# A change to a kernel

A Trainium2 kernel in Tile. Each change is traced through the code before it is run; then its result is given, and at the end why.

## The inputs

From the reference program:

~~~python
D_MODEL = 1024
BATCH = 1
SEQ = 2048
DEPTH = 1
CTX_LEN = 256
GRID_W = 64
D_MIX = D_MODEL
HEAD_DIM = 64
D_POOL = D_MIX // 4
D_RWKV = (D_MIX - D_POOL) // 2
D_HGRN = D_MIX - D_POOL - D_RWKV
POOL_WINDOWS = (2, 4, 8, 16)
N_POOL_GROUPS = len(POOL_WINDOWS)
POOL_GROUP = D_POOL // N_POOL_GROUPS
H_RWKV = D_RWKV // HEAD_DIM
H_HGRN = D_HGRN // HEAD_DIM
LORA_W = 64
LORA_A = 64
N_DIR = 2
HGRN_CHUNK = 32
D_RWKV_IN = 3 * D_RWKV + N_DIR * (LORA_W + LORA_A)
D_IN = D_POOL + D_RWKV_IN + 2 * D_HGRN + N_DIR * D_HGRN + D_MIX
ALPHA = float((2 * DEPTH) ** 0.25)
BETA = float((8 * DEPTH) ** -0.25)
LN_EPS = 1e-5
GN_EPS = 64e-5
RMS_EPS = 1e-6
kernel_name = "hybrid_pool_rwkv7_hgrn2_flow_block"
_drawn_inputs = setup_inputs
def setup_inputs(seed: int = 0) -> dict:
    key = jax.random.key(seed)
    ks = jax.random.split(key, 24)
    f32 = jnp.float32
    def nrm(k, shape, scale):
        return scale * jax.random.normal(k, shape, f32)
    return {
        "x": nrm(ks[0], (BATCH, SEQ, D_MODEL), 1.0),
        "c": nrm(ks[1], (BATCH, D_MODEL), 1.0),
        "ctx": nrm(ks[2], (BATCH, CTX_LEN, D_MODEL), 1.0),
        "c_ctx": nrm(ks[3], (D_MODEL,), 1.0),
        "mod_w": nrm(ks[4], (DEPTH, D_MODEL, 3 * D_MODEL), D_MODEL ** -0.5),
        "mod_b": nrm(ks[5], (DEPTH, 3 * D_MODEL), 0.02),
        "w_in": nrm(ks[6], (DEPTH, D_MODEL, D_IN), D_MODEL ** -0.5),
        "rwkv_shift": jnp.array([0.25, 0.5, 0.25], f32)[None, :, None] + nrm(ks[7], (DEPTH, 3, D_RWKV_IN), 0.05),
        "pool_w": nrm(ks[8], (DEPTH, N_POOL_GROUPS, POOL_GROUP, POOL_GROUP), POOL_GROUP ** -0.5),
        "pool_scale": 1.0 + nrm(ks[9], (DEPTH, D_POOL), 0.1),
        "rwkv_w0": jax.random.uniform(ks[10], (DEPTH, N_DIR, D_RWKV), f32, minval=-5.0, maxval=-0.5),
        "rwkv_w_up": nrm(ks[11], (DEPTH, N_DIR, LORA_W, D_RWKV), 0.5 * LORA_W ** -0.5),
        "rwkv_a0": nrm(ks[12], (DEPTH, N_DIR, D_RWKV), 0.1),
        "rwkv_a_up": nrm(ks[13], (DEPTH, N_DIR, LORA_A, D_RWKV), LORA_A ** -0.5),
        "rwkv_k_k": 0.85 + nrm(ks[14], (DEPTH, D_RWKV), 0.05),
        "rwkv_k_a": 1.0 + nrm(ks[15], (DEPTH, D_RWKV), 0.05),
        "rwkv_r_k": nrm(ks[16], (DEPTH, N_DIR, H_RWKV, HEAD_DIM), 0.1),
        "rwkv_gn_g": 1.0 + nrm(ks[17], (DEPTH, D_RWKV), 0.05),
        "rwkv_gn_b": nrm(ks[18], (DEPTH, D_RWKV), 0.02),
        "hgrn_lb_logits": nrm(ks[19], (N_DIR, DEPTH, D_HGRN), 0.5),
        "hgrn_norm_g": 1.0 + nrm(ks[20], (DEPTH, D_HGRN), 0.05),
        "w_out": nrm(ks[21], (DEPTH, D_MIX, D_MODEL), BETA * D_MIX ** -0.5),
        "ln_g": 1.0 + nrm(ks[22], (DEPTH, D_MODEL), 0.05),
        "ln_b": nrm(ks[23], (DEPTH, D_MODEL), 0.02),
    }
def setup_inputs(seed=0):
    import zlib
    import numpy as np
    out = dict(_drawn_inputs(seed))
    spreads = {}
    factors = {'ctx': 3.867,
     'c_ctx': 3.811,
     'mod_b': 3.877,
     'pool_scale': 4.506,
     'rwkv_w_up': 3.446,
     'rwkv_a0': 8.0,
     'rwkv_gn_g': 7.823,
     'rwkv_gn_b': 38.52,
     'hgrn_norm_g': 7.361,
     'ln_b': 2.913}
    for name, (base, spread) in spreads.items():
        noise = np.random.default_rng([zlib.crc32(name.encode()), seed]).standard_normal(out[name].shape)
        drawn = base * np.exp(spread * noise) if base else spread * noise
        out[name] = jnp.asarray(drawn.astype(out[name].dtype))
    for name, factor in factors.items():
        out[name] = (out[name] * factor).astype(out[name].dtype)
    return out
~~~

## The kernel

This version passes the check below. Parts that the changes do not touch are left out, as marked.

~~~python
import math
from contextlib import ExitStack
from itertools import chain
import numpy as np
import concourse.bass as bass
import concourse.tile as tile
from concourse import mybir
from concourse._compat import with_exitstack
F32 = mybir.dt.float32
F32R = mybir.dt.float32r
I32 = mybir.dt.int32
AF = mybir.ActivationFunctionType
ALU = mybir.AluOpType
AX = mybir.AxisListType
PSUM = bass.MemoryType.PSUM
DRAM = bass.MemoryType.DRAM
P = 128
D = 1024
KB = 8
T = 2048
TCTX = 256
NT = T + TCTX
NTB = NT // P
NPR = 3
CH = 64
NCH = NT // CH
# ... lines 27 to 44 stand in the diff
ROWP = PADL + GRID + PADR
ALPHA = float(2 ** 0.25)
DEC = -math.exp(-0.5)
LN_EPS, GN_EPS, RMS_EPS, KK_EPS = 1e-5, 64e-5, 1e-6, 1e-12
LEVELS = (1, 2, 4, 8, 16, 32)
B_POOL, B_R, B_K, B_V, B_XW, B_XA, B_Q, B_I, B_Z, B_G = 0, 2, 5, 8, 11, 12, 13, 16, 19, 25
WITH_CTX = range(B_I, B_G)
# ... lines 52 to 57 left out
C_ID = _cols(P)
# ... lines 59 to 64 left out
C_LVL = [[_cols(CH // 2) for _ in LEVELS] for _ in range(2)]
N_RES = _off
# ... lines 67 to 83 left out
def constants():
# ... lines 85 to 93 left out
    for b in range(2):
        for h in range(2):
            w = (2, 4, 8, 16)[2 * b + h]
            left, right = w // 2, w - 1 - w // 2
# ... lines 98 to 107 left out
        for li, b in enumerate(LEVELS):
# ... lines 109 to 114 left out
def hybrid_block(ctx: ExitStack, tc: tile.TileContext, x, ctxt, mod_w, w_in, w_up, a_up, pool_w,
                 w_out, rows, prm_d, cst_d, out, dbg=None):
    nc = tc.nc
    V, S, G, PE, SP = nc.vector, nc.scalar, nc.gpsimd, nc.tensor, nc.sync
    cpool = ctx.enter_context(tc.tile_pool(name="const", bufs=1))
    dram = ctx.enter_context(tc.tile_pool(name="scr", bufs=1, space=DRAM))
    cst = cpool.tile([P, N_RES], F32, name="cst")
    prm = cpool.tile([P, N_PRM], F32, name="prm")
    SP.dma_start(out=prm, in_=prm_d)
    SP.dma_start(out=cst, in_=cst_d[:, 0:N_RES])
    ident = cst[:, C_ID]
# ... lines 126 to 130 left out
    def scr(name, shape):
        t_ = dram.tile(shape, F32, name=name)
        return t_
    s_x = scr("s_x", [P, KB, NT])
# ... lines 135 to 141 left out
    s_g = scr("s_g", [8, P, T])
    s_pool = scr("s_pool", [2, P, T])
    s_y = scr("s_y", [2, T, 384])
    s_o = scr("s_o", [2, T, 384])
    s_gate = scr("s_gate", [1, D])
    mods = cpool.tile([P, 16, 2], F32, name="mods")
    sil = cpool.tile([P, KB, 2], F32, name="sil")
    S.activation(out=sil, in_=prm[:, Q_C].rearrange("p (k j) -> p k j", j=2), func=AF.Silu)
    ka1 = cpool.tile([P, 3], F32, name="ka1")
    V.tensor_scalar(out=ka1, in0=prm[:, Q_KA], scalar1=-1.0, scalar2=1.0, op0=ALU.mult, op1=ALU.add)
# ... lines 152 to 155 left out
    V.tensor_tensor(out=lbe, in0=prm[:, Q_LB], in1=prm[:, Q_LB], op=ALU.subtract)
    S.activation(out=lbe, in_=lbe, func=AF.Exp)
    V.reciprocal(out=lbw, in_=lbe)
    V.tensor_tensor(out=lbw, in0=lbe, in1=lbw, op=ALU.mult)
    V.tensor_tensor(out=lb, in0=lbw, in1=lbw, op=ALU.subtract)
    V.tensor_scalar(out=lb, in0=lb, scalar1=0.0, scalar2=None, op0=ALU.max)
    V.tensor_scalar(out=lb1, in0=lb, scalar1=-1.0, scalar2=1.0, op0=ALU.mult, op1=ALU.add)
    def layer_stats(pool, src, e):
# ... lines 164 to 166 left out
        mv = pool.tile([P, 2], F32, name="ln_mv")
        V.bn_aggr(out=mv, in_=st)
        rs = pool.tile([P, 1], F32, name="ln_rs")
        S.activation(out=rs, in_=mv[:, 1:2], func=AF.Sqrt, bias=eps[e], scale=1.0)
        V.reciprocal(out=rs, in_=rs)
        return mv[:, 0:1], rs
    lup = cpool.tile([P, 2, 384], F32, name="lup")
    SP.dma_start(out=lup[:, 0, :], in_=w_up)
# ... lines 175 to 186 stand in the diff
        G.memset(zero, 0.0)
        rst = xp.tile([P, TG], F32, name="rst")
        G.memset(rst, 1.0)
        G.memset(rst[:, 0:TG:CH], 0.0)
        with ExitStack() as pa:
            mp = pa.enter_context(tc.tile_pool(name="modw", bufs=3, reuse_waits="tile"))
            psm = pa.enter_context(tc.tile_pool(name="psm", bufs=1, space=PSUM, reuse_waits="tile"))
# ... lines 194 to 226 stand in the diff
        groups = [8] + list(range(8))
        def x_group(g):
            which = 0 if g < 8 else 1
            xts = []
            for j in range(2):
                src = x if g < 8 else ctxt
                r0 = (TG * g if g < 8 else 0) + P * j
                xt = t4.tile([P, D], F32, name="xt")
                S.dma_start(out=xt, in_=src[r0:r0 + P, :])
                mu, rs = layer_stats(sm, xt, LN_EPS)
                nm_ = sm.tile([P, 1], F32, name="nm")
# ... lines 238 to 241 left out
            for k2 in range(KB // 2):
                pt = pst.tile([P, 2, TG], F32, name="pt")
# ... lines 244 to 253 left out
        def split_group(xm):
            xh = xp.tile([P, KB, TG + 2], F32R, name="xh", bufs=2)
            xl = xp.tile([P, KB, TG + 2], F32R, name="xl", bufs=2)
# ... lines 257 to 259 left out
        def halo(g, cur, prev_cols, nxt):
            xh, xl = cur
# ... lines 262 to 268 left out
        def conv_block(blk, cur):
            xh, xl = cur
            j = blk - B_R
            ps = psp.tile([P, 512], F32, name="ps")
# ... lines 273 to 287 left out
            pl = psx.tile([P, 2, TG], F32, name="px")
# ... lines 289 to 306 left out
            pk = psx.tile([P, 2, TG], F32, name="px")
# ... lines 308 to 313 left out
        def values(g, p, v):
            tok = slice(TG * g, TG * g + TG)
            pt = psx.tile([P, 2, TG], F32, name="px")
# ... lines 317 to 322 left out
        def chunk_factors(g, p, d, st, k, kk, r):
# ... lines 324 to 338 left out
            pr, vr = PV[d]
            kr = sg.tile([P, NCG, 2 * CH], F32, name="kr")
            bk = sg.tile([P, NCG, 2 * CH], F32, name="bk")
# ... lines 342 to 354 left out
            if r is not None:
# ... lines 356 to 359 left out
                else:
                    bon = st["bon", p]
                    V.scalar_tensor_tensor(out=bon, in0=km, scalar=pc(Q_RK, 3 + p), in1=bon, op0=ALU.mult, op1=ALU.add)
                    V.tensor_tensor(out=bon, in0=bon, in1=r, op=ALU.mult)
        def bonus(g, p, st, v):
            pk = psx.tile([P, 2, TG], F32, name="px")
            PE.matmul(pk[:, 0, :], blk1, st["bon", p], start=True, stop=True)
            bo = small("bo")
            V.tensor_tensor(out=bo, in0=pk[:, 0, :], in1=v, op=ALU.mult)
            SP.dma_start(out=s_bon[p][:, TG * g:TG * g + TG], in_=bo)
# ... lines 370 to 375 stand in the diff
        ng, nb_ = len(groups), len(order)
        keep = xp.tile([P, KB, 2, ng], F32, name="keep")
        V.tensor_copy(out=keep[:, :, 0:1, 0], in_=xm[:, :, 0:1])
        V.tensor_copy(out=keep[:, :, 1:2, 0], in_=xm[:, :, TG - 1:TG])
        def next_x(gi):
            st_["xm"] = x_group(groups[gi])
            V.tensor_copy(out=keep[:, :, 0:1, gi], in_=st_["xm"][:, :, 0:1])
            V.tensor_copy(out=keep[:, :, 1:2, gi], in_=st_["xm"][:, :, TG - 1:TG])
        st_ = {}
        next_x(1)
        for gi, g in enumerate(groups):
# ... lines 387 to 409 left out
            for bi, blk in enumerate(order):
                if gi == 0:
                    load_weights(blk)
                if lat or not B_R <= blk < B_R + 3:
                    u[blk] = conv_block(blk, xs_[gi])
                for f in todo.pop(s0 + bi, ()):
                    f()
                if bi == XS and gi + 1 < ng:
                    xs_[gi + 1] = split_group(st_["xm"])
                if bi == XN and gi + 2 < ng:
                    next_x(gi + 2)
# ... lines 421 to 483 stand in the diff
            if func is None:
# ... lines 485 to 491 stand in the diff
            e = pool.tile([P, 512], F32, name="fe", bufs=2)
            S.copy(out=e[:, 0:n], in_=ps)
            pt = px_pool.tile([P, 512], F32, name="pa")
            for j in range(n // P):
# ... lines 496 to 502 stand in the diff
        def sink(pool, px_pool, sl, n, ps):
            nr = n // GRID
            pu = pool.tile([P, 8, ROWP], F32, name="fpu")
            cs = pool.tile([P, 8, ROWP], F32, name="fcs")
            G.memset(pu, 0.0)
            S.copy(out=pu[:, 0:nr, PADL:PADL + GRID], in_=ps.rearrange("p (r t) -> p r t", t=GRID))
            for r in range(nr):
                V.tensor_tensor_scan(out=cs[:, r, :], data0=cst[:, C_PRST], data1=pu[:, r, :], initial=0.0,
                                     op0=ALU.mult, op1=ALU.add)
            pd_ = pool.tile([P, 512], F32, name="fe", bufs=2)
            pd = pd_[:, 0:n].rearrange("p (r t) -> p r t", t=GRID)
            for h in range(2):
                w = (2, 4, 8, 16)[2 * b + h]
                left, right = w // 2, w - 1 - w // 2
                q = slice(64 * h, 64 * h + 64)
                V.tensor_tensor(out=pd[q], in0=cs[q, 0:nr, PADL + right:PADL + right + GRID],
                                in1=cs[q, 0:nr, PADL - left - 1:PADL - left - 1 + GRID], op=ALU.subtract)
            V.tensor_tensor(out=pd, in0=pd, in1=cst[:, C_ICNT[b]].unsqueeze(1).broadcast_to([P, nr, GRID]), op=ALU.mult)
            V.tensor_tensor(out=pd, in0=pd, in1=pu[:, 0:nr, PADL:PADL + GRID], op=ALU.subtract)
            pk = px_pool.tile([P, 512], F32, name="pa")
# ... lines 523 to 552 stand in the diff
        zbd = [[rc.tile([P, NPR, P], F32, name=f"zbd{d}{i}") for i in range(2)] for d in range(2)]
        for d in range(2):
            for i in range(2):
                G.memset(zbd[d][i], 0.0)
        dms = [rc.tile([P, NCH, NPR, 2], F32, name=f"dms{d}") for d in range(2)]
        for d in range(2):
            G.memset(dms[d], 0.0)
            pairs = ((slice(1, 32), slice(0, 31)), (slice(33, 36), slice(32, 35)), (slice(0, 1), slice(35, 36))) \
                if d == 0 else \
                ((slice(0, 31), slice(1, 32)), (slice(32, 35), slice(33, 36)), (slice(31, 32), slice(32, 33)))
            for h in range(2):
                hh = slice(64 * h, 64 * h + 64)
                for c, q in pairs:
                    V.tensor_tensor(out=dms[d][hh, c, :, h].rearrange("q c p -> q p c"), in0=beg[hh, d, :, c],
                                    in1=end[hh, d, :, q], op=ALU.mult)
        oin = rc.tile([96, 8, 32], F32, name="oin")
        SP.dma_start(out=oin, in_=cst_d[0:96, C_OIN].rearrange("q (a t) -> q a t", t=32))
        nblk = 2 * NPR
        def chunk(d, n):
            if n < 4:
                return 32 + (n if d == 0 else 3 - n)
            return n - 4 if d == 0 else 35 - n
        ws = {}
        def start(d, n):
# ... lines 577 to 583 stand in the diff
            ws[n][d] = dict(kr=kr, at=at, c=c)
            yield 1
            for h in range(2):
                hh = slice(64 * h, 64 * h + 64)
                pa = psa.tile([P, 512], F32, name="pa")
                pv = pa[:, 0:NPR * P].rearrange("q (p t) -> q p t", t=P)
                for p in range(NPR):
                    PE.matmul(pv[:, p, :], bk[hh, p, :], kr[hh, p, :], start=True, stop=True)
                V.tensor_tensor(out=at[:, h], in0=pv, in1=cst[:, C_MASK[d]].unsqueeze(1).broadcast_to([P, NPR, P]),
# ... lines 593 to 646 left out
        def merge(n):
# ... lines 648 to 654 left out
            for d in range(2):
# ... lines 656 to 663 left out
                px = psa.tile([P, 512], F32, name="pa")
# ... lines 665 to 677 left out
        def step(d, n):
            w = ws[n][d]
            lat = n >= 4
            pr, vr = PV[d]
            uv, kr, at, bt, tt, c = w["uv"], w["kr"], w["at"], w["bt"], w["tt"], w["c"]
            zc, zn = zbd[d][n % 2], zbd[d][(n + 1) % 2]
            py = psy.tile([P, NPR, 2, CH], F32, name="py")
# ... lines 685 to 699 left out
            if n + 1 < NCH:
# ... lines 701 to 705 left out
                tz = stp.tile([P, NPR, 2, CH], F32, name=f"tz{d}")
                V.tensor_tensor(out=tz, in0=zp.unsqueeze(2).broadcast_to([P, NPR, 2, CH]),
                                in1=zc.rearrange("q p (h e) -> q p h e", h=2), op=ALU.add)
                V.tensor_tensor(out=zn.rearrange("q p (h e) -> q p h e", h=2), in0=tz,
                                in1=dms[d][:, chunk(d, n + 1), :, :].unsqueeze(3).broadcast_to([P, NPR, 2, CH]),
                                op=ALU.mult)
            if lat:
                y2 = psu.tile([P, NPR, 2, CH], F32, name="pu")
                for p in range(NPR):
                    for h in range(2):
                        q = slice(0, P) if (p, h) != (NPR - 1, 1) else pr
                        PE.matmul(y2[vr, p, h, :], at[q, h, p, vr], uv[q, p, h, :], start=True, stop=True)
# ... lines 718 to 724 stand in the diff
                return
            ws[n] = {}
            gens = [start(d, n) for d in range(2)]
            while gens:
                for g_ in list(gens):
                    if next(g_, 0) == 0:
                        gens.remove(g_)
                yield 1
        def both(n):
            gens = [step(d, n) for d in range(2)]
            while gens:
                for g_ in list(gens):
                    if next(g_, 0) == 0:
                        gens.remove(g_)
                    yield 1
        def once(f, n):
            f(n)
            yield 1
        parts = [[(T, TCTX), (0, 512)], [(512, 512), (1024, 256)], [(1280, 256), (1536, 512)]]
        blocks = [(B_Q + p, to_dram(s_q[p])) for p in range(3)] + \
# ... lines 745 to 751 stand in the diff
            at(plan, n - 4 + R_GAT, 0, 1, once(gather, n))
# ... lines 753 to 782 stand in the diff
        hdone = [0, 0]
        def hlevels(d, n, w):
            lat = n > 0
            tw = HWIN if lat else TCTX
            t0 = T if n == 0 else ((n - 1) * HWIN if d == 0 else T - n * HWIN)
            tsl = slice(t0, t0 + tw)
            f = fq.tile([P, NPR, HWIN], F32, name=f"f{d}")
            SP.dma_start(out=f[:, :, 0:tw], in_=s_z[d][:, :, tsl].rearrange("b p t -> p b t"))
            it = wk.tile([P, nm, 384], F32, name=f"it{d}")
# ... lines 792 to 800 left out
            odd, even = (1, 0) if d == 0 else (0, 1)
            if lat:
                q = fq.tile([P, NPR, HWIN], F32, name=f"q{d}")
                SP.dma_start(out=q, in_=s_q[:, :, tsl].rearrange("b p t -> p b t"))
                qp = wk.tile([P, NPR, HWIN], F32, name=f"qp{d}")
# ... lines 806 to 809 left out
                sc = wk.tile([P, 2, NPR, nm, CH], F32, name=f"sc{d}")
                w.update(qp=qp, sc=sc)
            yield 1
            def scores(src, b, par, mask, qb):
                for h in range(2):
                    hh = slice(64 * h, 64 * h + 64)
                    S.copy(out=qb[hh, :, :, h, :].rearrange("q p c (i b) -> q (p c) i b", b=b),
                           in_=src[hh].rearrange("q p (c i j b) -> q (p c) i j b", c=nch, j=2, b=b)[:, :, :, par, :])
                pl = psl.tile([P, 2, NPR, nm, CH // 2], F32, name="pl")
                for p in range(NPR):
                    for c in range(nch):
# ... lines 821 to 830 stand in the diff
                    for p in range(NPR):
                        PE.matmul(pd[:, :, p, m], q[:, p, P * m:P * m + P], hsl[:, 3 * d + p, :], start=True, stop=True)
                V.tensor_tensor(out=sc.rearrange("q h p m t -> q (h p m) t"),
                                in0=cst[:, C_DIAG].unsqueeze(1).broadcast_to([P, 2 * NPR * nm, CH]),
                                in1=pd.rearrange("q h p m -> q (h p m)").unsqueeze(2).broadcast_to(
                                    [P, 2 * NPR * nm, CH]), op=ALU.mult)
            yield 1
# ... lines 838 to 844 stand in the diff
                        v_ = t_[:, :, 0:tw].rearrange("q p (i j b) -> q p i j b", j=2, b=b)[:, :, :, par, :]
                        eng.tensor_tensor(out=v_, in0=v_, in1=tv[:, :, :, 1 - par:2 - par].broadcast_to([P, NPR, nb, b]),
                                          op=ALU.mult)
                nt_ = stp.tile([P, NPR, nb], F32, name=f"tot{d}{li}", bufs=2 if li > 3 else 1)
                V.tensor_tensor(out=nt_, in0=tv[:, :, :, 0], in1=tv[:, :, :, 1], op=ALU.mult)
                tot = nt_
                yield 1
            w["tot"] = tot
        def hsteps(d, n, w):
            lat, tw, t0, ks, it, tot = w["lat"], w["tw"], w["t0"], w["ks"], w["it"], w["tot"]
            kt = stp.tile([P, NPR, nm, P], F32, name=f"kt{d}", bufs=1)
            for p in range(NPR):
                pt = pst.tile([P, 512], F32, name="pa")[:, 0:HWIN].rearrange("q (m c) -> q m c", c=P)
# ... lines 858 to 862 left out
            po = None
            for s in range(ncw):
                c = s if d == 0 else ncw - 1 - s
                m, par = c // 2, slice(64 * (c % 2), 64 * (c % 2) + 64)
                so_, sn = sbd[d][hdone[d] % 2], sbd[d][(hdone[d] + 1) % 2]
                if lat:
                    qp, sc = w["qp"], w["sc"]
                    if s % 2 == 0:
                        po = pso.tile([P, NPR, 2, CH], F32, name="po")
                    for p in range(NPR):
                        for h in range(2):
                            PE.matmul(po[par, p, h, :], sc[par, h, p, m, :], it[par, m, P * p + 64 * h:P * p + 64 * h + 64],
                                      start=(p == 0 and h == 0), stop=False)
                    for p in range(NPR):
                        PE.matmul(po[par, p, :, :], qp[:, p, CH * c:CH * c + CH], so_[:, p, :],
                                  start=False, stop=(p == NPR - 1))
# ... lines 879 to 918 stand in the diff
                w = {}
# ... lines 920 to 934 stand in the diff
        def heads(t_):
            return t_.rearrange(h3, e=64)
        def head_rms(t_, e):
            sq = qp_.tile([P, 4, 384], F32, name="sq")
            S.activation(out=sq, in_=t_, func=AF.Square)
            ss = sm.tile([P, 24], F32, name="ss")
            V.tensor_reduce(out=ss, in_=heads(sq), axis=AX.X, op=ALU.add)
# ... lines 942 to 944 left out
        def readout(g, mix):
            sl = slice(512 * g, 512 * g + 512)
            def load(name, src):
                t_ = rc.tile([P, 4, 384], F32, name=name)
# ... lines 949 to 979 left out
            for b in range(2, KB):
                p = (b - 2) % 3
                src = ya if b < 5 else oa
                pt = psg.tile([P, 4, P], F32, name="pg")
# ... lines 984 to 997 left out
                yield 1
        def project_out(g, j, mix):
            ti = 4 * g + j
            xt = xo.tile([P, D], F32, name="xt2")
            S.dma_start(out=xt, in_=x[P * ti:P * ti + P, :])
            tj = slice(P * j, P * j + P)
# ... lines 1004 to 1012 stand in the diff
            mu, rs = layer_stats(sm, xt, LN_EPS)
            nm_ = sm.tile([P, 1], F32, name="nm2")
            V.scalar_tensor_tensor(out=nm_, in0=mu, scalar=-1.0, in1=rs, op0=ALU.mult, op1=ALU.mult)
            S.activation(out=xt, in_=xt, func=AF.Identity, scale=rs, bias=nm_)
            G.tensor_tensor(out=xt, in0=xt, in1=lng, op=ALU.mult)
            G.tensor_tensor(out=xt, in0=xt, in1=lnb, op=ALU.add)
            SP.dma_start(out=out[P * ti:P * ti + P, :], in_=xt)
# ... lines 1020 to 1024 left out
        SP.dma_start(out=lng, in_=rows[1:2, :].partition_broadcast(P))
        SP.dma_start(out=lnb, in_=rows[2:3, :].partition_broadcast(P))
# ... lines 1027 to 1032 left out
def layout(i):
# ... lines 1034 to 1055 left out
    rows = np.stack([f["mod_b"][0, 2048:], f["ln_g"][0], f["ln_b"][0]])
    w_in = np.ascontiguousarray(f["w_in"][0].reshape(KB, P, 33, P).transpose(2, 1, 0, 3))
# ... lines 1058 to 1060 left out
def kernel(**inputs):
# ... lines 1062 to 1065 left out
    for name, a in layout(inputs).items():
        a = np.ascontiguousarray(a)
        arrays[f"in_{name}_dram"] = a
        args.append(nc.dram_tensor(f"in_{name}_dram", a.shape, mybir.dt.from_np(a.dtype), kind="ExternalInput").ap())
    args.append(nc.dram_tensor("out_0_dram", (T, D), F32, kind="ExternalOutput").ap())
# ... lines 1071 to 1074 left out
~~~

## The check

Each version is built for the chip and then run in the instruction-level simulator with its race detector on. The run must end, and the outputs must be finite and agree with the reference within bounds. A version can fail by a data race, a semaphore race, a deadlock, NaN or inf, wrong values, a read of memory that it has not written, or a refusal by the build. The simulator fills memory that was never written with NaN and refuses most reads of bytes that still belong to an earlier tile. Tile gives a tile its slot at its first write; tiles of one tag take their slots in the order in which the code first writes them, while other ready work may be reordered; a deadlock over slots is found when the kernel is built.

## Change 1, to the kernel above

~~~diff
--- before.py
+++ after.py
@@ -27,18 +27,23 @@
 TG = 256
 NCG = TG // CH
 HWIN = 256
-XS, XN = 1, 3
+WB = 2
+GR = 2
+QUEUES = ("sync", "sync", "sync", "gpsimd", "gpsimd")
+FTOK = 768
+XS = 2
+XN = 3
 NG_R = 5
-R_PRE = (-0.175, 0.1313)
-R_GAT = 1.157
-R_SOL = (1.482, 1.255)
-R_MER = (3.26, 0.225)
-R_STP = (-0.1, 0.231)
-R_FIL = (0.05, 10.818)
-H_LEV = (-0.181, 0.091, 0.134)
-H_STP = (-0.172, 0.293, 0.039)
-H_FIL = (-0.106, 6.703)
-H_OW = (6.417, 12.396)
+R_PRE = (-0.157, 0.092)
+R_GAT = 1.268
+R_SOL = (1.614, 1.287)
+R_MER = (3.198, 0.225)
+R_STP = (-0.229, 0.231)
+R_FIL = (0.05, 10.8)
+H_LEV = (-0.094, 0.091, 0.105)
+H_STP = (-0.224, 0.296, 0.047)
+H_FIL = (-0.255, 10.317)
+H_OW = (6.044, 19.017)
 PV = ((slice(0, 64), slice(64, 128)), (slice(64, 128), slice(0, 64)))
 GRID = 64
 PADL, PADR = 9, 7
@@ -175,12 +180,15 @@
     SP.dma_start(out=lup[:, 1, :], in_=a_up)
     beg = cpool.tile([P, 2, NPR, NCH], F32, name="beg")
     end = cpool.tile([P, 2, NPR, NCH], F32, name="end")
-    def split_block(pool, wf, blk, wh, wl, eng):
-        SP.dma_start(out=wf, in_=w_in[blk])
+    QX, QW, QE, QY, QO = (getattr(nc, q) for q in QUEUES)
+    def split(wf, wh, wl, eng):
         S.copy(out=wh, in_=wf)
         eng.tensor_tensor(out=wl, in0=wf, in1=wh.bitcast(F32), op=ALU.subtract)
+    def split_block(wf, blk, wh, wl, eng, queue=None):
+        (queue or SP).dma_start(out=wf, in_=w_in[blk])
+        split(wf, wh, wl, eng)
     with ExitStack() as ph:
-        wres = ph.enter_context(tc.tile_pool(name="wres", bufs=1, reuse_waits="tile"))
+        wres = ph.enter_context(tc.tile_pool(name="wres", bufs=1, side="right", reuse_waits="tile"))
         xp = ph.enter_context(tc.tile_pool(name="xp", bufs=1, reuse_waits="tile"))
         t4 = ph.enter_context(tc.tile_pool(name="t4", bufs=3, reuse_waits="tile"))
         zero = xp.tile([P, KB, 1], F32, name="zero")
@@ -194,33 +202,36 @@
             mb = mp.tile([P, 16], F32, name="mb", bufs=1)
             V.tensor_copy(out=mb[:, 0:8], in_=prm[:, Q_MB][:, 0:8])
             V.tensor_scalar(out=mb[:, 8:16], in0=prm[:, Q_MB][:, 8:16], scalar1=1.0, scalar2=None, op0=ALU.add)
-            pms = [psm.tile([2, 512], F32, name=f"pm{j}") for j in range(4)]
+            pms = psm.tile([P, 512], F32, name="pm")
             for k in range(KB):
                 mt = mp.tile([P, 2048], F32, name="mt")
                 SP.dma_start(out=mt, in_=mod_w[P * k:P * k + P, 0:2048])
                 for j in range(4):
-                    PE.matmul(pms[j], sil[:, k, :], mt[:, 512 * j:512 * j + 512], start=(k == 0), stop=(k == KB - 1))
-            mr = mp.tile([2, 2048], F32, name="mr", bufs=1)
+                    PE.matmul(pms[32 * j:32 * j + 2], sil[:, k, :], mt[:, 512 * j:512 * j + 512], start=(k == 0),
+                              stop=(k == KB - 1))
+            mr = mp.tile([P, 512], F32, name="mr", bufs=1)
             pt = psm.tile([P, 16, 2], F32, name="pmt")
             for j in range(4):
-                V.tensor_copy(out=mr[:, 512 * j:512 * j + 512], in_=pms[j])
+                r2 = slice(32 * j, 32 * j + 2)
+                if j % 2:
+                    S.copy(out=mr[r2], in_=pms[r2])
+                else:
+                    V.tensor_copy(out=mr[r2], in_=pms[r2])
                 for q in range(4):
-                    PE.transpose(out=pt[:, 4 * j + q, :], in_=mr[:, 512 * j + P * q:512 * j + P * q + P],
-                                 identity=ident[0:2, 0:2])
+                    PE.transpose(out=pt[:, 4 * j + q, :], in_=mr[r2, P * q:P * q + P], identity=ident[r2, r2])
             V.tensor_tensor(out=mods, in0=pt, in1=mb.unsqueeze(2).broadcast_to([P, 16, 2]), op=ALU.add)
-        t1 = ph.enter_context(tc.tile_pool(name="t1", bufs=30, side="right", reuse_waits="tile"))
-        sg = ph.enter_context(tc.tile_pool(name="sg", bufs=3, side="right", reuse_waits="tile"))
-        sm = ph.enter_context(tc.tile_pool(name="sm", bufs=4, side="right", reuse_waits="tile"))
+        t1 = ph.enter_context(tc.tile_pool(name="t1", bufs=30, reuse_waits="tile"))
+        sg = ph.enter_context(tc.tile_pool(name="sg", bufs=3, reuse_waits="tile"))
+        sm = ph.enter_context(tc.tile_pool(name="sm", bufs=4, reuse_waits="tile"))
         psp = ph.enter_context(tc.tile_pool(name="psp", bufs=3, space=PSUM, reuse_waits="tile"))
         pst = ph.enter_context(tc.tile_pool(name="pst", bufs=2, space=PSUM, reuse_waits="tile"))
         psx = ph.enter_context(tc.tile_pool(name="psx", bufs=3, space=PSUM, reuse_waits="tile"))
         order = [B_XW, B_XA, B_K, B_K + 1, B_K + 2, B_R, B_V, B_R + 1, B_V + 1, B_R + 2, B_V + 2]
-        whs, wls = {}, {}
+        whs = {blk: wres.tile([P, KB, P], F32R, name=f"wh{blk}") for blk in reversed(order)}
+        wls = {blk: wres.tile([P, KB, P], F32R, name=f"wl{blk}") for blk in reversed(order)}
         def load_weights(blk):
             wf = t4.tile([P, KB, P], F32, name="xt")
-            whs[blk] = wres.tile([P, KB, P], F32R, name=f"wh{blk}")
-            wls[blk] = wres.tile([P, KB, P], F32R, name=f"wl{blk}")
-            split_block(t4, wf, blk, whs[blk], wls[blk], V)
+            split_block(wf, blk, whs[blk], wls[blk], V)
         def small(name, n=TG):
             t_ = t1.tile([P, TG + 8], F32, name="t")
             return t_[:, 0:n]
@@ -370,6 +381,23 @@
         todo = {}
         def at_slot(i, f):
             todo.setdefault(i, []).append(f)
+        gacc = xp.tile([P, 512], F32, name="gacc")
+        def gate_part(k):
+            if k == 0:
+                for j in range(2):
+                    SP.dma_start(out=gacc[32 * j:32 * j + 1], in_=rows[0:1, 512 * j:512 * j + 512])
+            mt = t4.tile([P, D], F32, name="xt")
+            SP.dma_start(out=mt, in_=mod_w[P * k:P * k + P, 2048:3072])
+            pg = psx.tile([P, 2, TG], F32, name="px")
+            for j in range(2):
+                PE.matmul(pg[32 * j:32 * j + 2], sil[:, k, :], mt[:, 512 * j:512 * j + 512], start=True, stop=True)
+            for j in range(2):
+                q = slice(32 * j, 32 * j + 1)
+                V.tensor_tensor(out=gacc[q], in0=pg[q].rearrange("q a t -> q (a t)"), in1=gacc[q], op=ALU.add)
+                if k == KB - 1:
+                    SP.dma_start(out=s_gate[:, 512 * j:512 * j + 512], in_=gacc[q])
+        for k in range(KB):
+            at_slot(len(order) + 2 + GR * k, lambda k=k: gate_part(k))
         xm = x_group(groups[0])
         xs_ = {0: split_group(xm)}
         edge = {0: None}
@@ -421,63 +449,51 @@
         for i in sorted(todo):
             for f in todo[i]:
                 f()
-    def filler(pool, xpool, ps_pool, px_pool, parts, blocks, tg):
+    big = ctx.enter_context(tc.tile_pool(name="big", bufs=1, side="right", reuse_waits="tile"))
+    mid = ctx.enter_context(ExitStack())
+    fp = mid.enter_context(tc.tile_pool(name="fp", bufs=1, side="right", reuse_waits="tile"))
+    psf = mid.enter_context(tc.tile_pool(name="psf", bufs=2, space=PSUM, reuse_waits="tile"))
+    side = {}
+    def filler(parts, blocks):
         for part in parts:
             n_all = sum(n for _, n in part)
-            xh = xpool.tile([P, KB, tg], F32R, name="fx")
-            xl = xpool.tile([P, KB, tg], F32R, name="fx")
+            xh, xl = [], []
             for k in range(KB):
-                xs = pool.tile([P, tg], F32, name="fxs", bufs=2)
+                xh.append(big.tile([P, FTOK], F32R, name=f"fxh{k}"))
+                xl.append(big.tile([P, FTOK], F32R, name=f"fxl{k}"))
+                xs = fp.tile([P, FTOK], F32, name="fxs", bufs=2)
                 o = 0
                 for t0, n in part:
-                    SP.dma_start(out=xs[:, o:o + n], in_=s_x[:, k, t0:t0 + n])
+                    QX.dma_start(out=xs[:, o:o + n], in_=s_x[:, k, t0:t0 + n])
                     o += n
-                S.copy(out=xh[:, k, 0:n_all], in_=xs[:, 0:n_all])
-                V.tensor_tensor(out=xl[:, k, 0:n_all], in0=xs[:, 0:n_all], in1=xh[:, k, 0:n_all].bitcast(F32),
-                                op=ALU.subtract)
+                split(xs[:, 0:n_all], xh[k][:, 0:n_all], xl[k][:, 0:n_all], V)
             def weights(blk):
-                wf = pool.tile([P, KB, P], F32, name="fwf")
-                wh = pool.tile([P, KB, P], F32R, name="fwh", bufs=2)
-                wl = pool.tile([P, KB, P], F32R, name="fwl", bufs=2)
-                split_block(pool, wf, blk, wh, wl, G)
+                wh = fp.tile([P, KB, P], F32R, name="fwh", bufs=2)
+                wl = fp.tile([P, KB, P], F32R, name="fwl", bufs=WB)
+                wf = fp.tile([P, KB, P], F32, name="fwf")
+                split_block(wf, blk, wh, wl, G, QW)
                 return wh, wl
             nxt = weights(blocks[0][0])
             for bi, (blk, sink) in enumerate(blocks):
                 wh, wl = nxt
                 if bi + 1 < len(blocks):
                     nxt = weights(blocks[bi + 1][0])
+                xs = fp.tile([P, FTOK], F32, name="fxs", bufs=2)
                 o = 0
                 for t0, n in part:
                     sl = slice(t0, t0 + n)
                     if t0 < T or blk in WITH_CTX:
-                        ps = ps_pool.tile([P, 512], F32, name="fps")
+                        ps = psf.tile([P, 512], F32, name="fps")
                         i = 0
                         for a, b in ((wh, xh), (wl, xh), (wh, xl)):
                             for k in range(KB):
-                                PE.matmul(ps[:, 0:n], a[:, k, :], b[:, k, o:o + n], start=(i == 0), stop=(i == 23))
+                                PE.matmul(ps[:, 0:n], a[:, k, :], b[k][:, o:o + n], start=(i == 0), stop=(i == 23))
                                 i += 1
                                 if i % 6 == 0 and i < 24:
                                     yield 1
-                        sink(pool, px_pool, sl, n, ps[:, 0:n])
+                        sink(fp, side["ps"], sl, n, ps[:, 0:n])
                         yield 1
                     o += n
-    def gate_row(pool, ps_pool):
-        row = pool.tile([P, 512], F32, name="fe", bufs=2)[0:1]
-        SP.dma_start(out=row[:, 0:512], in_=rows[0:1, 0:512])
-        row2 = pool.tile([P, 512], F32, name="fe", bufs=2)[0:1]
-        SP.dma_start(out=row2[:, 0:512], in_=rows[0:1, 512:1024])
-        for j, r_ in enumerate((row, row2)):
-            pg = ps_pool.tile([P, 512], F32, name="fps")
-            for k in range(0, KB, 2):
-                mt = pool.tile([P, KB, P], F32, name="fwf")
-                mv = mt.rearrange("q (a b) c -> q a (b c)", a=2)
-                SP.dma_start(out=mv, in_=mod_w[P * k:P * k + 2 * P, 2048 + 512 * j:2560 + 512 * j].rearrange(
-                    "(a p) n -> p a n", p=P))
-                for a in range(2):
-                    PE.matmul(pg[0:2, :], sil[:, k + a, :], mv[:, a, :], start=(k + a == 0), stop=(k + a == KB - 1))
-                yield 1
-            V.tensor_tensor(out=r_[:, 0:512], in0=pg[0:1, :], in1=r_[:, 0:512], op=ALU.add)
-            SP.dma_start(out=s_gate[:, 512 * j:512 * j + 512], in_=r_[:, 0:512])
     def to_dram(dst, func=None):
         def sink(pool, px_pool, sl, n, ps):
             e = pool.tile([P, 512], F32, name="fe", bufs=2)
@@ -485,7 +501,7 @@
                 S.copy(out=e[:, 0:n], in_=ps)
             else:
                 S.activation(out=e[:, 0:n], in_=ps, func=func)
-            SP.dma_start(out=dst[:, sl], in_=e[:, 0:n])
+            QE.dma_start(out=dst[:, sl], in_=e[:, 0:n])
         return sink
     def to_tokens(dst, p):
         def sink(pool, px_pool, sl, n, ps):
@@ -496,7 +512,7 @@
                 PE.transpose(out=pt[:, P * j:P * j + P], in_=e[:, P * j:P * j + P], identity=ident)
             tk = pool.tile([P, 512], F32, name="fe", bufs=2)
             S.copy(out=tk[:, 0:n], in_=pt[:, 0:n])
-            SP.dma_start(out=dst[sl, P * p:P * p + P].rearrange("(j p) c -> p j c", p=P),
+            QE.dma_start(out=dst[sl, P * p:P * p + P].rearrange("(j p) c -> p j c", p=P),
                          in_=tk[:, 0:n].rearrange("q (j c) -> q j c", c=P))
         return sink
     def pooled(b):
@@ -523,30 +539,29 @@
             PE.matmul(pk[:, 0:n], pw[:, b, :], pd_[:, 0:n], start=True, stop=True)
             e = pool.tile([P, 512], F32, name="fe", bufs=2)
             S.activation(out=e[:, 0:n], in_=pk[:, 0:n], func=AF.Copy, scale=pc(Q_PS, b))
-            SP.dma_start(out=s_pool[b][:, sl], in_=e[:, 0:n])
+            QE.dma_start(out=s_pool[b][:, sl], in_=e[:, 0:n])
         return sink
     def run(gen, k=None):
         i = 0
         while (k is None or i < k) and next(gen, 0) != 0:
             i += 1
-    def at(plan, t_, dt, n_, gen):
+    def at(plan, t_, dt, n_, gen, rest=True):
         for i in range(n_):
-            plan.append((t_ + dt * i, len(plan), gen))
+            plan.append((t_ + dt * i, len(plan), gen, rest))
     def follow(plan):
-        for _, _, gen in sorted(plan, key=lambda e: e[:2]):
+        for _, _, gen, _ in sorted(plan, key=lambda e: e[:2]):
             run(gen, 1)
-        for _, _, gen in plan:
-            run(gen)
+        for _, _, gen, rest in plan:
+            if rest:
+                run(gen)
     pw = cpool.tile([P, 2, P], F32, name="pw")
     SP.dma_start(out=pw, in_=pool_w)
     with ExitStack() as ph:
-        fp = ph.enter_context(tc.tile_pool(name="fp", bufs=1, reuse_waits="tile"))
-        fxp = ph.enter_context(tc.tile_pool(name="fxp", bufs=2, reuse_waits="tile"))
+        wk = ph.enter_context(tc.tile_pool(name="wk", bufs=5, reuse_waits="tile"))
+        rc = ph.enter_context(tc.tile_pool(name="rc", bufs=1, reuse_waits="tile"))
+        stp = ph.enter_context(tc.tile_pool(name="stp", bufs=1, reuse_waits="tile"))
         tp = ph.enter_context(tc.tile_pool(name="tp", bufs=2, reuse_waits="tile"))
-        wk = ph.enter_context(tc.tile_pool(name="wk", bufs=5, side="right", reuse_waits="tile"))
-        rc = ph.enter_context(tc.tile_pool(name="rc", bufs=1, side="right", reuse_waits="tile"))
-        stp = ph.enter_context(tc.tile_pool(name="stp", bufs=1, side="right", reuse_waits="tile"))
-        psf = ph.enter_context(tc.tile_pool(name="psf", bufs=2, space=PSUM, reuse_waits="tile"))
+        tb = ph.enter_context(tc.tile_pool(name="tb", bufs=2, reuse_waits="tile"))
         psa = ph.enter_context(tc.tile_pool(name="psa", bufs=2, space=PSUM, reuse_waits="tile"))
         psy = ph.enter_context(tc.tile_pool(name="psy", bufs=1, space=PSUM, reuse_waits="tile"))
         psu = ph.enter_context(tc.tile_pool(name="psu", bufs=3, space=PSUM, reuse_waits="tile"))
@@ -577,7 +592,7 @@
             c = chunk(d, n)
             pr, vr = PV[d]
             kr = wk.tile([P, NPR, P], F32, name=f"kr{d}")
-            bk = tp.tile([P, NPR, P], F32, name=f"bk{d}")
+            bk = tb.tile([P, NPR, P], F32, name=f"bk{d}")
             SP.dma_start(out=bk, in_=s_bk[d, c])
             SP.dma_start(out=kr, in_=s_kr[d, c])
             at = wk.tile([P, 2, NPR, P], F32, name=f"at{d}")
@@ -718,7 +733,7 @@
                 ys = stp.tile([P, NPR, 2, CH], F32, name=f"ys{d}")
                 S.copy(out=ys[vr], in_=y2[vr])
                 G.tensor_tensor(out=ys[vr], in0=ys[vr], in1=pp[vr], op=ALU.add)
-                G.dma_start(out=s_y[d, CH * c:CH * c + CH, :], in_=ys[vr].rearrange("q p h e -> q (p h e)"))
+                QY.dma_start(out=s_y[d, CH * c:CH * c + CH, :], in_=ys[vr].rearrange("q p h e -> q (p h e)"))
             yield 1
         def prepare(n):
             if n >= NCH:
@@ -745,7 +760,12 @@
                  [(B_Z + 3 * d + p, to_dram(s_z[d][p])) for d in range(2) for p in range(3)] + \
                  [(B_I + p, to_tokens(s_it, p)) for p in range(3)] + \
                  [(B_G + b, to_dram(s_g[b], AF.Silu)) for b in range(NG_R)]
-        fill = chain(filler(fp, fxp, psf, psa, parts, blocks, 768), gate_row(fp, psf))
+        parts2 = [[(0, 512), (512, 256)], [(768, 256), (1024, 512)], [(1536, 512)]]
+        blocks2 = [(B_POOL + b, pooled(b)) for b in range(2)] + \
+                  [(B_G + b, to_dram(s_g[b], AF.Silu)) for b in range(NG_R, 8)]
+        side["ps"] = psa
+        fill1 = filler(parts, blocks)
+        fill = chain(fill1, filler(parts2, blocks2))
         plan = []
         for n in range(NCH):
             at(plan, n - 4 + R_PRE[0], R_PRE[1], 5, prepare(n))
@@ -753,30 +773,26 @@
             at(plan, n - 4 + R_SOL[0], R_SOL[1] / 62, 64, solve(n))
             at(plan, n - 4 + R_MER[0], R_MER[1], 5, merge(n))
             at(plan, n + R_STP[0], R_STP[1], 7, both(n))
-        at(plan, R_FIL[0] - 4, 1 / R_FIL[1], 480, fill)
+        at(plan, R_FIL[0] - 4, 1 / R_FIL[1], int((NCH + 4 - R_FIL[0]) * R_FIL[1]), fill, rest=False)
         follow(plan)
-    big = ctx.enter_context(tc.tile_pool(name="big", bufs=4, side="right", reuse_waits="tile"))
+        run(fill1)
+    bigl = ctx.enter_context(tc.tile_pool(name="bigl", bufs=1, reuse_waits="tile"))
     with ExitStack() as ph:
-        stp = ph.enter_context(tc.tile_pool(name="hs", bufs=2, reuse_waits="tile"))
-        rc = ph.enter_context(tc.tile_pool(name="hc", bufs=1, reuse_waits="tile"))
-        wk = ph.enter_context(tc.tile_pool(name="hw", bufs=2, reuse_waits="tile"))
-        fq = ph.enter_context(tc.tile_pool(name="hq", bufs=1, reuse_waits="tile"))
-        fp = ph.enter_context(tc.tile_pool(name="hfp", bufs=1, reuse_waits="tile"))
-        psf = ph.enter_context(tc.tile_pool(name="hpsf", bufs=2, space=PSUM, reuse_waits="tile"))
+        fq = ph.enter_context(tc.tile_pool(name="hq", bufs=1, side="right", reuse_waits="tile"))
+        rc = ph.enter_context(tc.tile_pool(name="hc", bufs=1, side="right", reuse_waits="tile"))
+        wk = ph.enter_context(tc.tile_pool(name="hw", bufs=2, side="right", reuse_waits="tile"))
+        stp = ph.enter_context(tc.tile_pool(name="hs", bufs=2, side="right", reuse_waits="tile"))
         psl = ph.enter_context(tc.tile_pool(name="psl", bufs=2, space=PSUM, reuse_waits="tile"))
         pst = ph.enter_context(tc.tile_pool(name="psk", bufs=1, space=PSUM, reuse_waits="tile"))
+        side["ps"] = pst
         pso = ph.enter_context(tc.tile_pool(name="pso", bufs=1, space=PSUM, reuse_waits="tile"))
         pss = ph.enter_context(tc.tile_pool(name="pss", bufs=2, space=PSUM, reuse_waits="tile"))
         nm, nch = HWIN // P, HWIN // CH
-        sbd = [[rc.tile([P, NPR, P], F32, name=f"sbd{d}{i}") for i in range(2)] for d in range(2)]
+        sbd = [[stp.tile([P, NPR, P], F32, name=f"sbd{d}{i}", bufs=1) for i in range(2)] for d in range(2)]
         qbs = [[rc.tile([P, NPR, nch, 2, CH // 2], F32, name=f"qb{d}{i}") for i in range(2)] for d in range(2)]
         for d in range(2):
             for t_ in sbd[d] + qbs[d]:
                 G.memset(t_, 0.0)
-        lvm = [rc.tile([P, len(LEVELS), nm, CH // 2], F32, name=f"lvm{d}") for d in range(2)]
-        for d in range(2):
-            for li in range(len(LEVELS)):
-                V.tensor_copy(out=lvm[d][:, li], in_=cst[:, C_LVL[d][li]].unsqueeze(1).broadcast_to([P, nm, CH // 2]))
         hsl = rc.tile([P, 2 * NPR, 2], F32, name="hsl")
         V.tensor_tensor(out=hsl, in0=blk1[:, 0:P:64].unsqueeze(1).broadcast_to([P, 2 * NPR, 2]),
                         in1=lb1.unsqueeze(2).broadcast_to([P, 2 * NPR, 2]), op=ALU.mult)
@@ -821,10 +837,10 @@
                         PE.matmul(pl[64 * (c % 2):64 * (c % 2) + 64, :, p, c // 2, :], ks[:, p, CH * c:CH * c + CH],
                                   qb[:, p, c, :, :], start=True, stop=True)
                 V.copy_predicated(
-                    out=sc.rearrange("q h p m (i j b) -> q (h p) (m i) j b", j=2, b=b)[:, :, :, par, :],
-                    mask=mask.bitcast(I32).rearrange("q m (i b) -> q (m i) b", b=b).unsqueeze(1).broadcast_to(
-                        [P, 2 * NPR, nm * CH // 2 // b, b]),
-                    data=pl.rearrange("q h p m (i b) -> q (h p) (m i) b", b=b))
+                    out=sc.rearrange("q h p m (i j b) -> q (h p m) i j b", j=2, b=b)[:, :, :, par, :],
+                    mask=mask.bitcast(I32).rearrange("q (i b) -> q i b", b=b).unsqueeze(1).broadcast_to(
+                        [P, 2 * NPR * nm, CH // 2 // b, b]),
+                    data=pl.rearrange("q h p m (i b) -> q (h p m) i b", b=b))
             if lat:
                 pd = psl.tile([P, 2, NPR, nm], F32, name="pl")
                 for m in range(nm):
@@ -838,7 +854,7 @@
             tot = f
             for li, b in enumerate(LEVELS):
                 if lat:
-                    scores(qp, b, odd, lvm[d][:, li], qbs[d][li % 2])
+                    scores(qp, b, odd, cst[:, C_LVL[d][li]], qbs[d][li % 2])
                 nb = tw // (2 * b)
                 tv = tot[:, :, 0:2 * nb].rearrange("q p (i j) -> q p i j", j=2)
                 for t_, par, eng in (((qp, odd, V), (ks, even, G)) if lat else ((ks, even, G),)):
@@ -879,40 +895,35 @@
                     if s % 2 == 1:
                         os_ = stp.tile([P, 384], F32, name="os")
                         S.copy(out=os_, in_=po.rearrange("q p h e -> q (p h e)"))
-                        G.dma_start(out=s_o[d, t0 + P * m:t0 + P * m + P, :], in_=os_)
+                        QO.dma_start(out=s_o[d, t0 + P * m:t0 + P * m + P, :], in_=os_)
                 ps = pss.tile([P, NPR, CH], F32, name="ps")
                 for p in range(NPR):
                     for h in range(2):
                         hh = slice(64 * h, 64 * h + 64)
                         PE.matmul(ps[hh, p, :], kt[par, p, m, hh], it[par, m, P * p + 64 * h:P * p + 64 * h + 64],
                                   start=True, stop=True)
-                tz = stp.tile([P, NPR, CH], F32, name=f"hz{d}", bufs=1)
-                gam = tot[:, :, c:c + 1].broadcast_to([P, NPR, CH])
-                for h in range(2):
-                    hh = slice(64 * h, 64 * h + 64)
-                    G.tensor_tensor(out=tz[hh], in0=so_[hh, :, hh], in1=gam[hh], op=ALU.mult)
-                    V.tensor_tensor(out=sn[hh, :, hh], in0=ps[hh], in1=tz[hh], op=ALU.add)
+                for p in range(NPR):
+                    for h in range(2):
+                        hh = slice(64 * h, 64 * h + 64)
+                        V.scalar_tensor_tensor(out=sn[hh, p, hh], in0=so_[hh, p, hh], scalar=tot[hh, p, c:c + 1],
+                                               in1=ps[hh, p, :], op0=ALU.mult, op1=ALU.add)
                 hdone[d] += 1
                 yield 1
-        blocks = [(B_POOL + b, pooled(b)) for b in range(2)] + \
-                 [(B_G + b, to_dram(s_g[b], AF.Silu)) for b in range(NG_R, 8)]
-        fill = filler(fp, big, psf, pst, [[(512 * j, 512)] for j in range(4)], blocks, 512)
         def out_weights():
-            gtb = fp.tile([P, D], F32, name="fwf")
+            gtb = fp.tile([P, KB, P], F32R, name="fwh", bufs=2).bitcast(F32).rearrange("q k c -> q (k c)")
             SP.dma_start(out=gtb, in_=s_gate.partition_broadcast(P))
-            for hf in range(2):
-                wh = big.tile([P, KB, 512], F32R, name="fx")
-                wl = big.tile([P, KB, 512], F32R, name="fx")
-                woh.append(wh)
-                wol.append(wl)
-                for k in range(KB):
-                    wf = fp.tile([P, 512], F32, name="fxs", bufs=2)
-                    SP.dma_start(out=wf, in_=w_out[P * k:P * k + P, 512 * hf:512 * hf + 512])
-                    G.tensor_tensor(out=wf, in0=wf, in1=gtb[:, 512 * hf:512 * hf + 512], op=ALU.mult)
-                    S.copy(out=wh[:, k, :], in_=wf)
-                    V.tensor_tensor(out=wl[:, k, :], in0=wf, in1=wh[:, k, :].bitcast(F32), op=ALU.subtract)
-                    yield 1
-        woh, wol = [], []
+            for k in range(KB):
+                wf = fp.tile([P, KB, P], F32, name="fwf").rearrange("q k c -> q (k c)")
+                SP.dma_start(out=wf, in_=w_out[P * k:P * k + P, :])
+                G.tensor_tensor(out=wf, in0=wf, in1=gtb, op=ALU.mult)
+                for j, (pool, nm_, c) in enumerate(((big, "fx", slice(0, FTOK)), (bigl, "wo", slice(FTOK, D)))):
+                    n = c.stop - c.start
+                    wh = pool.tile([P, n], F32R, name=f"{nm_}h{k}")
+                    wl = pool.tile([P, n], F32R, name=f"{nm_}l{k}")
+                    split(wf[:, c], wh, wl, V)
+                    wo[k, j] = (wh, wl)
+                yield 1
+        wo = {}
         plan = []
         for n in range(1 + T // HWIN):
             for d in range(2):
@@ -920,15 +931,16 @@
                 at(plan, n + H_LEV[0] + H_LEV[2] * d, H_LEV[1], 9, hlevels(d, n, w))
                 at(plan, n + 1 + H_STP[0] + H_STP[2] * d, H_STP[1], 6, hsteps(d, n, w))
         at(plan, H_FIL[0], 1 / H_FIL[1], 150, fill)
-        at(plan, H_OW[0], 1 / H_OW[1], 20, chain(fill, out_weights()))
+        at(plan, H_OW[0], 1 / H_OW[1], 9, chain(fill, out_weights()))
         follow(plan)
+    mid.close()
     with ExitStack() as ph:
-        xo = ph.enter_context(tc.tile_pool(name="ox", bufs=4, reuse_waits="tile"))
-        sm = ph.enter_context(tc.tile_pool(name="os", bufs=2, reuse_waits="tile"))
-        mxp = ph.enter_context(tc.tile_pool(name="mxp", bufs=12, reuse_waits="tile"))
-        qp_ = ph.enter_context(tc.tile_pool(name="oq", bufs=1, reuse_waits="tile"))
-        wk = ph.enter_context(tc.tile_pool(name="ow", bufs=4, reuse_waits="tile"))
-        rc = ph.enter_context(tc.tile_pool(name="oc", bufs=1, reuse_waits="tile"))
+        rc = ph.enter_context(tc.tile_pool(name="oc", bufs=1, side="right", reuse_waits="tile"))
+        wk = ph.enter_context(tc.tile_pool(name="ow", bufs=4, side="right", reuse_waits="tile"))
+        qp_ = ph.enter_context(tc.tile_pool(name="oq", bufs=1, side="right", reuse_waits="tile"))
+        mxp = ph.enter_context(tc.tile_pool(name="mxp", bufs=12, side="right", reuse_waits="tile"))
+        xo = ph.enter_context(tc.tile_pool(name="ox", bufs=4, side="right", reuse_waits="tile"))
+        sm = ph.enter_context(tc.tile_pool(name="os", bufs=2, side="right", reuse_waits="tile"))
         psg = ph.enter_context(tc.tile_pool(name="psg", bufs=3, space=PSUM, reuse_waits="tile"))
         pso = ph.enter_context(tc.tile_pool(name="pso2", bufs=4, space=PSUM, reuse_waits="tile"))
         h3 = "q j (h e) -> q (j h) e"
@@ -1004,9 +1016,15 @@
             for hf in range(2):
                 po = pso.tile([P, 512], F32, name="po2")
                 i = 0
-                for a, b in ((0, woh), (1, woh), (0, wol)):
+                for a, b in ((0, 0), (1, 0), (0, 1)):
                     for k in range(KB):
-                        PE.matmul(po, mix[k][a][:, tj], b[hf][:, k, :], start=(i == 0), stop=(i == 23))
+                        if hf == 0:
+                            PE.matmul(po, mix[k][a][:, tj], wo[k, 0][b][:, 0:512], start=(i == 0), stop=(i == 23))
+                        else:
+                            PE.matmul(po[:, 0:FTOK - 512], mix[k][a][:, tj], wo[k, 0][b][:, 512:FTOK],
+                                      start=(i == 0), stop=False)
+                            PE.matmul(po[:, FTOK - 512:512], mix[k][a][:, tj], wo[k, 1][b],
+                                      start=False, stop=(i == 23))
                         i += 1
                 V.scalar_tensor_tensor(out=xt[:, 512 * hf:512 * hf + 512], in0=xt[:, 512 * hf:512 * hf + 512],
                                        scalar=ALPHA, in1=po, op0=ALU.mult, op1=ALU.add)
~~~

### Trace

1. The diff, hunk by hunk.
 - Constants: new `WB`, `GR`, `QUEUES` and `FTOK = 768`; `XS` 1→2; retuned schedule times.
 - `split_block` is divided into `split` plus a DMA; `wres` moves to the right side.
 - Modulation: four `pm{j}` tiles become one `[P, 512]` bank at rows 32j; `mr` becomes `[P, 512]`; transposes take `mr[r2]`. `t1`, `sg`, `sm` move left; the `wh`/`wl` tiles are created early.
 - `gate_part` replaces `gate_row`, with tags `gacc`, `xt`, `px`.
 - `filler` uses pools `big`, `fp`, `psf` that outlive the phase, with per-k tags `fxh{k}`/`fxl{k}`; queue names change in the sinks.
 - RWKV: pools reordered, `bk` goes to `tb`, fill is split into `fill1` plus a second filler.
 - HGRN: pools go right, `lvm` is removed, the mask view changes, the state update becomes `scalar_tensor_tensor`, `out_weights` is rebuilt.
 - Output: pools go right; `wo[k, j]` splits columns at 768.

2. Modulation matmuls. `PE.matmul(pms[32 * j:32 * j + 2], sil[:, k, :], ...)` has K=128, M=2, N=512: one full bank, one quadrant per j. At k=0 each j uses start. Does j=1's start clear j=0's bits? The Trainium skill's PSUM page gives the zero region as bank × the quadrants written, so the four groups stay independent through k=7. Different column tiles may share a bank.

3. The copies into `mr`. V takes j=0 and 2, S takes j=1 and 3, each reading two rows of one bank and writing the same rows of `mr`. Tile serializes two engines on one bank of a tensor, so these run V, S, V, S. Rows 2–31 of each quadrant stay unwritten in `mr`, but only `mr[r2, ...]` is read. `ident[r2, r2]` is the diagonal 2×2 block, an identity on the same partitions.

4. The transposes. All 16 write `pt`, one bank, with K=2 at rows 0, 32, 64, 96: four row tiles where there was one. Do row tiles collide? The skill's PSUM page says writes from different row tiles into one bank × quadrant must not overlap, and Tile gives two TensorE instructions queue order only. No semaphore orders j=1's transposes after j=0's. What separates them is the copy: transposes of j=1 need `S.copy(out=mr[r2], ...)`, which starts after V's copy of j=0. By the skill's cycle table that copy of 512 elements from PSUM costs (172+512)/1.2 ≈ 570 ns, while j=0's four transposes, each with a two-column output, start at the end of V's copy. Two-column matmuls sit near the issue floor, plus a drain under 200 ns, so four, even with several fp32 passes, should be over before 570 ns. The j=1 to j=2 gap is V's (120+512)/0.96 ≈ 658 ns. So there is separation in time, not a formal ordering; a detector that demands order across row tiles would object. This stays the riskiest access.

5. `load_weights`. Each blk has its own tag with one buffer, first written in the loading order; 22 × 4 KiB as before. `wf` is written by SP, then read by S and V.

6. `gate_part`, k=0..7 at slots 13, 15, …, 27. At k=0 SP fills `gacc` rows 0 and 32. The matmul `pg[32 * j:32 * j + 2]` is `[2, 2, 256]` against a 512-column rhs; the passing line `po[par, p, :, :]` with `so_[:, p, :]` already mixes such views. Every k uses start and stop, and V adds row q to `gacc[q]`: one PSUM input, both on partition 32j. At k=7 `s_gate` receives both halves. Leftover slots are flushed by `for i in sorted(todo)`. Each `xt` and `px` tile is finished inside its call, so it holds no slot across groups. `gacc` adds 2 KiB per partition; the phase total cannot be formed from the printed lines.

7. `XS = 2`, `XN = 3`. `split_group(st_["xm"])` runs at bi=2, before `next_x(gi+2)` replaces `xm` at bi=3. The order holds; `halo`'s body is left out.

8. Filler lifetime. fill1 yields 4 per output tile. Part 0 has 9 context tiles and 17 latent tiles: 104. Parts 1 and 2 have 34 each: 136 + 136. The total is 376. The plan gives int(39.95 × 10.8) = 431 steps, so fill1 ends and 55 steps of the second filler follow. `run(fill1)` would finish any rest while `psa` is live. Does a suspended second filler touch closed pools? Its tiles are in `big`, `fp`, `psf`, all on `ctx` or `mid`, and `side["ps"]` is looked up when the sink is called; by the next phase it is `pst`. The lookup closes it.

9. Filler buffers. Part 1's `fxh{k}` waits for part 0's matmuls, all earlier in code. The second `xs = fp.tile(... name="fxs", bufs=2)` in the block loop is never written or read. A tile takes its slot at first write, so this one takes none. Weights: the third `fwh` waits for the first block's matmuls, already issued, so no cycle forms.

10. Pool nesting and banks. RWKV: psf 2 + psa 2 + psy 1 + psu 3 = 8. HGRN: psf 2 + psl 2 + psk 1 + pso 1 + pss 2 = 8. Right side: `big`, `fp`, then the HGRN pools, which close before `mid.close()` pops `fp`; the output pools follow. Stack order is kept. `big` is 16 × 3 KiB = 48 KiB, equal to the old `fxp`; with `bigl` 16 × 1 KiB it equals the old 64 KiB.

11. The mask. `sc` viewed `(h p m) i j b` has 12 outer items; the mask broadcasts `[P, 12, 32/b, b]`, and data is `[P, 12, 32/b, b]`. At b=1 that is 12×32×1, at b=32 it is 12×1×32. `lvm` was a copy of `C_LVL` repeated over m, so the bits agree.

12. State update. `in0=so_[hh, p, hh]` (SBUF), `in1=ps[hh, p, :]` (PSUM), scalar `tot[hh, p, c:c + 1]`: one PSUM tensor, same starting quadrant. It gives state × gamma + ps, as before. Off-diagonal blocks keep the memset zero in `sbd`, now in `stp` with `bufs=1`.

13. `out_weights`. `chain(fill, out_weights())` issues it after the filler. `gtb` holds one `fwh` slot as F32 while no other `fwh` is requested. `fwf` with one buffer serialises eight k. `big` tags `fxh{k}` match 768 columns; `woh{k}` is 256.

14. `project_out`, hf=1. At i=0 the first matmul, columns 0–255, starts and clears the whole bank's bits; the second, columns 256–511, has `start=False` and finds clear bits, so it overwrites. Through i=23 both add. Columns 512:768 come from `wo[k, 0]` and 768:1024 from `wo[k, 1]`; all pairs are written for k=0..7.

15. Weighing. Values, lifetimes, banks and operand rules close on printed lines. The open risk is step 4's shared `pt` bank, separated by the serialised copies but by no wait; the unformed phase-one total and the unused `fxs` tile are smaller doubts. The forecast is that the version passes.

Verdict before the run: it passes the check (chance of passing: 68 in 100).

### Result

The version failed with a data race.

~~~text
PsumBankConflict: PSUM bank conflict (core 0): PE WRITE(pmt_171) and the earlier PE WRITE(pmt_171) both use PSUM bank 1, partitions 0-31, and nothing orders them: the earlier instruction is PE instruction #44 and engine PE is only synchronized with PE instructions through #40. PSUM collision: two Tensor Engine matmuls from different row tiles (stationary operands at SBUF partitions 0 and 32, tiling mode 32x128) write the same PSUM bank quadrant (partitions 0-127 and 0-127) without ordering. The PE array runs different row tiles of one tiling mode concurrently; on trn2 this is NRT error 1004 (PSUM_COLLISION) at 4 or more fp32 columns per matmul and silently wrong sums at 1-2 columns.
Prior Instruction I-176 :  PE Matmult out=[dt.float32@pmt_171_set+6:[[32, 128], [1, 2]]] in=[dt.float32@cst_60_set:[[1172, 2], [1, 2]], dt.float32@mr_170_set+384:[[512, 2], [1, 128]]] start_tensor_calc=True stop_tensor_calc=True is_transpose=True tile_size=(32, 128) tile_position=(0, 0) 
Current Instruction I-178 :  PE Matmult wait:S[Activation_49]>=9 out=[dt.float32@pmt_171_set+8:[[32, 128], [1, 2]]] in=[dt.float32@cst_60_set+37536:[[1172, 2], [1, 2]], dt.float32@mr_170_set+16384:[[512, 2], [1, 128]]] start_tensor_calc=True stop_tensor_calc=True is_transpose=True tile_size=(32, 128) tile_position=(32, 0) 
~~~

## Trying a fix

Step 4 found it: `pmt_171` takes j=0's last transpose (I-176, row tile 0) and j=1's first (I-178, row tile 32), and PE is synchronized only through #40, short of #44. Each row tile needs its own bank; the later j=2 and j=3 transposes share the slip.

~~~diff
--- before.py
+++ after.py
@@ -211,5 +211,4 @@
                               stop=(k == KB - 1))
             mr = mp.tile([P, 512], F32, name="mr", bufs=1)
-            pt = psm.tile([P, 16, 2], F32, name="pmt")
             for j in range(4):
                 r2 = slice(32 * j, 32 * j + 2)
@@ -218,7 +217,9 @@
                 else:
                     V.tensor_copy(out=mr[r2], in_=pms[r2])
+                pt = psm.tile([P, 4, 2], F32, name=f"pmt{j}")
                 for q in range(4):
-                    PE.transpose(out=pt[:, 4 * j + q, :], in_=mr[r2, P * q:P * q + P], identity=ident[r2, r2])
-            V.tensor_tensor(out=mods, in0=pt, in1=mb.unsqueeze(2).broadcast_to([P, 16, 2]), op=ALU.add)
+                    PE.transpose(out=pt[:, q, :], in_=mr[r2, P * q:P * q + P], identity=ident[r2, r2])
+                V.tensor_tensor(out=mods[:, 4 * j:4 * j + 4, :], in0=pt,
+                                in1=mb[:, 4 * j:4 * j + 4].unsqueeze(2).broadcast_to([P, 4, 2]), op=ALU.add)
         t1 = ph.enter_context(tc.tile_pool(name="t1", bufs=30, reuse_waits="tile"))
         sg = ph.enter_context(tc.tile_pool(name="sg", bufs=3, reuse_waits="tile"))
~~~

Each of the four tiles `pmt0` to `pmt3` is padded to its own bank and written from one row tile only, so no pair of row tiles meets. With `pm` the pool holds 5 of 8 banks and closes before `psp`, `pst` and `psx` open. The four adds cover columns 0 to 15 of `mods` with the same values. The larger risk is a second fault later in the long change, which the early stop at this conflict could have hidden. Chance of passing: 80 in 100.

The patched version passed the check.

The run confirms that with four `pmt{j}` tiles the conflict is gone; the patched version was not run on a chip. The patch cures the fault and keeps the `[P, 512]` layout. It gives up the single `pmt` bank and the single add: three more PSUM banks and three more VectorE adds. "Each row tile needs its own bank" is too strong: one shared row tile, or a wait covering the earlier write, would also do.

## Why change 1 failed

The rule that decides is in the PSUM page of the Trainium skill: queue order is no ordering between different row tiles of one tiling mode that write one bank quadrant. Before the change, `mr` was `[2, 2048]` and each transpose took `ident[0:2, 0:2]`, so all 16 used row tile 0 and queue order was enough.

A chip is exposed if the two writes overlap in time: the message gives silently wrong sums for writes of one or two columns, and these have two. Whether they would overlap there was not run.

The trace in hindsight. Step 4 found the exact place and the rule, then let a time estimate overrule it: "So there is separation in time, not a formal ordering; a detector that demands order across row tiles would object." The check states that a race detector is on, and a race is two accesses that nothing orders, so a margin in nanoseconds closes nothing. The runs do not test the estimate itself. `S.copy` for j=1 depends on `pms` and `mr`, never on j=0's transposes, so a wait for that copy cannot order PE after them. The estimate was also weak: it left out the load of each transpose's 128-column stationary operand, which the skill's TensorE page puts at about 128/1.2 ≈ 107 ns, so about 427 ns for four before any further fp32 pass.

Step 15 then said that banks "close on printed lines", named this bank as the open risk in its next sentence, and still forecast a pass. Step 3's checks of `mr` and `ident[r2, r2]` hold, and the patched version passes with both unchanged. The smaller doubts of step 15, the phase-one total and the unused `fxs` tile, brought no failure in that run either.

To carry over. When a change moves the SBUF start partition of matmul or transpose operands between 0, 32, 64 and 96, check whether the different row tiles write one PSUM bank quadrant. If they do, in one tiling mode, keep the operands in one row tile, require a wait that covers the earlier TensorE write or an explicit drain, or give each row tile its own bank; queue order or an estimated time gap does not count.
